# A change to a kernel

A Trainium2 kernel in raw Bass. Each change is traced through the code before it is run; then its result is given, and at the end why.

## The inputs

From the reference program:

~~~python
D_MODEL = 1024
BATCH = 1
SEQ = 256
DEPTH = 2
A_HEADS = 4
A_KEY_DIM = 128
A_VAL_DIM = 128
A_KEY_WIDTH = A_HEADS * A_KEY_DIM
A_WIDTH = A_HEADS * A_VAL_DIM
HGRN_CHUNK = 64
B_WIDTH = D_MODEL - A_WIDTH
B_BLOCKS = 8
B_BLOCK_DIM = B_WIDTH // B_BLOCKS
B_CONV = 4
RG_C = 8.0
C_HEADS = 16
C_HEAD_DIM = D_MODEL // C_HEADS
Q_BLOCK = 128
D_FF = 2816
FFN_CONV = 3
EPS = 1e-6
N_EVEN = (DEPTH + 1) // 2
N_ODD = DEPTH // 2
EVEN_SIZES = (A_KEY_WIDTH, A_KEY_WIDTH, A_WIDTH, A_WIDTH, B_WIDTH, B_WIDTH)
EVEN_IN = sum(EVEN_SIZES)
ODD_SIZES = (D_MODEL, D_MODEL, D_MODEL, C_HEADS)
ODD_IN = sum(ODD_SIZES)
N_MIXERS = 2
N_EVEN_2 = (DEPTH + 1) // 2
N_ODD_2 = DEPTH // 2
MLA_HEADS = 16
QK_NOPE = 64
QK_ROPE = 32
V_DIM = 64
Q_LORA = 384
KV_LORA = 256
MLA_IN = Q_LORA + KV_LORA + QK_ROPE
ROPE_THETA = 10000.0
NEG_INF = -1e30
S5_GROUP = 16
S5_GROUPS = D_MODEL // S5_GROUP
S5_STATE = 64
DT_MIN = 0.001
DT_MAX = 0.1
N_EXPERTS = 8
TOP_K = 2
D_FF_EXPERT = 3584
def setup_inputs(seed=0):
    out = dict(first_inputs(seed))
    for name, value in second_inputs(seed + 1).items():
        if name != "x":
            out[name + "_2"] = value
    return out
def setup_inputs(seed=0):
    import zlib
    import numpy as np
    out = dict(_drawn_inputs(seed))
    spreads = {}
    factors = {'hgrn_lb_logits': 4.924,
     'rg_ba': 8.0,
     'rg_bx': 8.0,
     'ffn_conv_b': 3.364,
     'mix_norm_2': 2.893,
     'mla_q_norm_2': 8.0,
     'mla_kv_norm_2': 5.224,
     's5_lambda_re_2': 64.0,
     's5_lambda_im_2': 26.824,
     's5_log_dt_2': 39.2,
     's5_b_re_2': 59.384,
     's5_b_im_2': 50.248,
     's5_c_re_2': 29.936,
     's5_c_im_2': 51.24,
     'ffn_norm_2': 3.825}
    for name, (base, spread) in spreads.items():
        noise = np.random.default_rng([zlib.crc32(name.encode()), seed]).standard_normal(out[name].shape)
        drawn = base * np.exp(spread * noise) if base else spread * noise
        out[name] = __import__('jax').numpy.asarray(drawn.astype(out[name].dtype))
    for name, factor in factors.items():
        out[name] = (out[name] * factor).astype(out[name].dtype)
    return out
~~~

## The kernel

This version passes the check below. Parts that the changes do not touch are left out, as marked.

~~~python
from contextlib import ExitStack
import numpy as np
import concourse.bass as bass
from concourse import mybir
P = 128
T = 256
D = 1024
KD = D // P
HEADS = 16
HD = D // HEADS
ROPE = 32
EPS = 1e-6
# ... lines 13 to 29 left out
WORK = 4
# ... lines 31 to 72 left out
TILE0, _t = {}, 0
for _name in LINEAR_ORDER:
    TILE0[_name] = _t
# ... lines 76 to 81 left out
NORMS = [("n0", 8), ("n1", 8), ("n2", 8), ("n3", 8), ("n4", 8), ("n5", 8), ("n6", 8), ("n7", 8),
         ("m0", 8), ("mq", 3), ("mkv", 2), ("m1", 8), ("m2", 8), ("m3", 8), ("mf", 8)]
NORM_NO = {n: i for i, (n, _) in enumerate(NORMS)}
SQ0, _t = {}, 0
for _name, _c in NORMS:
    SQ0[_name] = _t
    _t += _c
PRE = ("n0", "n2", "n4", "n6", "m0", "mq", "mkv", "m1", "m2", "m3", "mf")
H0, Y0, _h, _t = {}, {}, 0, 0
for _name, _c in NORMS:
    if _name in PRE:
        H0[_name] = _h
        _h += _c
# ... lines 95 to 100 stand in the diff
_t = 0
for _name, _c in [("norm_gains", 64), ("lb_logits", 12), ("hgrn_norm", 4), ("rg_conv_w", 16),
                  ("rg_conv_b", 4), ("rg_ba", 4), ("rg_bx", 4), ("rg_lambda", 4),
                  ("ffn_conv_w", 2 * 3 * 2 * FF_TILES), ("ffn_conv_b", 2 * 2 * FF_TILES),
                  ("mix_norm", 16), ("ffn_norm", 16), ("final_norm", 8), ("q_norm", 3),
# ... lines 106 to 116 left out
class Order:
    def __init__(self, eng, sem):
        self.eng, self.sem, self.n = eng, sem, 0
# ... lines 120 to 123 left out
    def wait(self, n=None):
        self.eng.wait_ge(self.sem, self.n if n is None else n)
def build_program(nc, a):
    ctx = ExitStack()
    with ctx:
        def sb(name, shape, dt=F32):
            return ctx.enter_context(nc.sbuf_tensor(name, shape, dt))
        def sem(name):
            return ctx.enter_context(nc.semaphore(name))
        slots = [sb(f"slot{i}", [P, SLOT]) for i in range(SLOTS)]
        xT = sb("xT", [P, KD, T])
        hT = sb("hT", [P, KD, T])
        sq = sb("sq", [P, KD, T])
        yT = sb("yT", [P, KD, T])
        mixT = sb("mixT", [P, KD, T])
        proj = sb("proj", [P, 20, T])
# ... lines 140 to 147 left out
        ones = sb("ones", [P, P])
        rms = sb("rms", [P, T])
        rstd = sb("rstd", [P, T])
        stat = sb("stat", [P, HEADS, 9])
        tiny = sb("tiny", [P, 24, 8])
        idx = sb("idx", [P, 2, 8], mybir.dt.uint32)
        col = sb("col", [P, 32])
# ... lines 155 to 161 left out
        before = cst[:, CST["before"]:CST["before"] + P]
        pair_row = cst[:, CST["pair"]:CST["pair"] + PAIRS]
        iota8 = cst[:, CST["iota8"]:CST["iota8"] + 8]
        def v(name, i, n=1):
            return vec[:, VEC[name] + i:VEC[name] + i + n]
        def part(start, tiles=1):
            return scr[:, start * T:(start + tiles) * T]
        ps = ctx.enter_context(nc.psum_tensor("ps", [P, 8, 512], F32))
        def acc(i):
            return ps[:, i // 2, (i % 2) * T:(i % 2) * T + T]
        def work(i):
            return ps[:, 4 + i % WORK, 0:T]
# ... lines 174 to 177 left out
        def sum_of(name):
            return ps[:, 4, 0:T] if name in ("n3", "n7") else acc(0)
# ... lines 180 to 195 left out
        x_turned = sem("x_turned")
        x_ready = sem("x_ready")
        h_ready = sem("h_ready")
        y_scaled = sem("y_scaled")
# ... lines 200 to 205 stand in the diff
        tile_taken = sem("tile_taken")
        up_ready = sem("up_ready")
        gate_init = sem("gate_init")
        gate_conv = sem("gate_conv")
# ... lines 210 to 216 left out
        hg = {n: sem("hg_" + n) for n in (
            "forget", "logf", "bcum", "decay", "exps", "gated", "vturned", "vtaken", "scores",
            "scopied", "masked", "kturned", "ktaken", "upd", "state", "out", "outtaken", "total",
            "root", "lbdiff", "lbexp")}
# ... lines 221 to 227 stand in the diff
            "astep", "cstep", "kcopied", "kernel", "aturned", "ataken", "bu", "rotated", "turned", "sums", "state", "y", "ysum", "z")}
        rt = {n: sem("rt_" + n) for n in (
            "logits", "sums", "root", "diff", "exp", "comb", "spread", "taken", "diag", "hturned", "weights")}
        fin = {n: sem("fin_" + n) for n in ("tokens", "root", "row", "rowtaken", "ytaken", "yeready")}
# ... lines 232 to 249 left out
        cum, fz, fa = (scr[0:HEADS, i * T:(i + 1) * T] for i in range(3))
        negc = scr[0:HEADS, 4 * T:4 * T + 3 * P]
        mraw = part(0, 6).rearrange("p (a n) -> p a n", a=6)
# ... lines 253 to 295 left out
        def _(sp):
# ... lines 297 to 302 left out
            for name in STREAM:
# ... lines 304 to 316 left out
                if name == "ffn2":
                    sp.wait_ge(x_ready, 6 * KD)
# ... lines 319 to 338 left out
        def _(pool):
            pool.memset(ones[:, :], 1.0).then_inc(cleared, 1)
# ... lines 341 to 352 left out
                pool.tensor_tensor(sv, sv, ss[q % 2], ALU.subtract).then_inc(s5["phase"], 1)
# ... lines 354 to 363 left out
        def _(act):
            own = Order(act, act_own)
            def squares(name, src, ready, first, at_=0):
                for c in range(dict(NORMS)[name]):
                    act.wait_ge(ready, first + c + 1)
                    act.activation(sq[:, at_ + c], src[:, c], ACT.Square).then_inc(sq_ready, 1)
            def root(name):
                n = NORM_NO[name]
                act.wait_ge(sum_ready, n + 1)
                if n:
                    act.wait_ge(rstd_ready, n)
                act.activation(rms[:, :], sum_of(name), ACT.Sqrt, bias=EPS,
                               scale=1.0 / (P * dict(NORMS)[name])).then_inc(rms_ready, 1)
# ... lines 377 to 382 stand in the diff
                src = (ps[:, 2 + n % 2, 0:T] if phase == "s5_in" else
                       even_tile(i) if phase == "even_in" else work(n))
                act.activation(dst, src, func, **kw).then_inc(tile_taken, 1)
            def post_linear_norm(phase, name):
                for i in range(KD + 1):
                    if i < KD:
                        take(phase, i, yT[:, i])
                    if i:
                        act.wait_ge(tile_taken, TILE0[phase] + i)
                        act.activation(sq[:, i - 1], yT[:, i - 1], ACT.Square).then_inc(sq_ready, 1)
                root(name)
            def post_ffn_norm(no, name):
                for i in range(KD):
                    act.wait_ge(acc_ready, no * KD + i // 2 * 2 + 2)
                    act.activation(sq[:, i], acc(i), ACT.Square).then_inc(sq_ready, 1)
                root(name)
            def hgrn_rglru():
# ... lines 400 to 404 left out
                def outputs(b):
# ... lines 406 to 408 left out
                    act.activation(sq[:, 2 * b:2 * b + 2].rearrange("p a n -> p (a n)"),
                                   ps[:, 2 + b, :], ACT.Square).then_inc(hg["outtaken"], 1)
# ... lines 411 to 420 left out
                act.activation(en, bc, ACT.Exp, scale=-1.0).then_inc(hg["exps"], 1)
# ... lines 422 to 443 left out
                act.activation(rm, rm, ACT.Sqrt).then_inc(rg["root"], 1)
                take("even_in", 16, proj[:, 12], ACT.Sigmoid)
                for b in range(2):
                    act.wait_ge(hg["scores"], b + 1)
# ... lines 448 to 455 left out
                for b in range(2):
                    act.wait_ge(hg["total"], b + 1)
                    act.activation(rr[:, b * 512:(b + 1) * 512], ps[:, 4 + b, :], ACT.Sqrt, bias=EPS,
                                   scale=1.0 / P).then_inc(hg["root"], 1)
                for i in range(22, 24):
                    take("even_in", i, proj[:, i - 4], ACT.Gelu_apprx_tanh)
            def attention(kind):
                n0 = at0[kind]
                p0 = n0 // 2
                def exponents(h):
                    act.wait_ge(at["max"], n0 + h + 1)
                    if h >= 4:
                        act.wait_ge(at["pturned"], n0 + h - 3)
# ... lines 469 to 471 left out
                    act.activation(pbuf[h % 4][:, P:3 * P], ps[:, 4 + h % 4, P:3 * P], ACT.Exp,
                                   bias=stat[:, h, 4:5], scale=scale_of[kind],
                                   accum_out=stat[:, h, 6:7]).then_inc(at["exp"], 1)
                def turned(p):
                    act.wait_ge(at["pturned"], n0 + 2 * p + 1)
                    if p >= 2:
                        act.wait_ge(at["out"], p0 + p - 1)
                    act.activation(pTs[2 * p % 4], ps[:, 2, 0:3 * P], ACT.Copy
                                   ).then_inc(at["eventaken"], 1)
                def mixed(p):
                    act.wait_ge(at["out"], p0 + p + 1)
                    act.activation(mixT[:, p], ps[:, p % 2, 0:T], ACT.Copy).then_inc(mix_ready, 1)
                exponents(0)
                exponents(1)
                for p in range(HEADS // 2):
                    if p + 1 < HEADS // 2:
                        exponents(2 * p + 2)
                        exponents(2 * p + 3)
                    turned(p)
# ... lines 491 to 505 stand in the diff
                own.mark(act.activation(fa, fz, ACT.Abs))
                own.wait()
# ... lines 508 to 516 stand in the diff
                def hidden(j, f, i):
                    n = f + FT0[phase]
                    if phase == "moe":
                        act.wait_ge(up_ready, 2 * n + 1)
                        act.activation(gbuf[j % 4], pair(j, 0), ACT.Silu).then_inc(gate_act, 1)
                        return
                    act.wait_ge(up_scaled, 2 * n + 1)
                    if not conv:
                        act.activation(gbuf[j % 4], gnorm[j % 2], ACT.Silu).then_inc(gate_act, 1)
# ... lines 526 to 531 left out
                    act.activation(gbuf[j % 4], gnorm[j % 2], ACT.Identity, bias=bias, scale=tap
# ... lines 533 to 537 left out
                    act.activation(vbuf[j % 4], vnorm[j % 2], ACT.Identity, bias=bias_v,
                                   scale=tap_v).then_inc(val_init, 1)
# ... lines 540 to 547 left out
            def s5_parameters(k):
# ... lines 549 to 551 left out
                act.wait_ge(s5["angle"], 1)
                act.activation(s5p[:, MAG], s5p[:, LA], ACT.Exp).then_inc(s5["mag"], 1)
                act.activation(s5p[:, SIN], s5p[:, RED], ACT.Sin).then_inc(s5["trig"], 1)
                own.mark(act.activation(s5p[:, ABS], s5p[:, RED], ACT.Abs))
                own.wait()
# ... lines 557 to 565 stand in the diff
                act.wait_ge(at["reduced"], 1)
                act.activation(sin, red, ACT.Sin).then_inc(at["trig"], 1)
                own.mark(act.activation(mag_, red, ACT.Abs))
                own.wait()
                act.activation(cos, mag_, ACT.Sin, scale=-1.0, bias=float(np.pi / 2)
                               ).then_inc(at["trig"], 1)
                root("mkv")
                for i in range(8):
                    take("mla_uq", i, proj[:, i])
                for i in range(8, 12):
                    take("mla_uq", i, qpe_raw[:, i - 8])
                for i in range(8):
                    take("mla_uk", i, proj[:, 8 + i])
                take_values(4)
# ... lines 580 to 582 left out
            def s5_mixer():
                pre_norm("m2")
                def steps(q):
                    if q:
                        act.wait_ge(s5["phase"], q)
                    for j in range(4):
                        act.activation(sv[:, j], pair_row, ACT.Copy,
                                       scale=s5p[:, PHI2, 4 * q + j:4 * q + j + 1]
# ... lines 591 to 608 left out
                for b in range(4):
                    act.wait_ge(s5["bturned"], b + 1)
                    act.activation(vtok[:, b // 2, (b % 2) * 512:(b % 2) * 512 + 512],
                                   ps[:, 4 + b, :], ACT.Copy).then_inc(s5["btaken"], 1)
# ... lines 613 to 615 left out
                for b in range(4):
                    act.wait_ge(s5["aturned"], b + 1)
                    act.activation(aT[:, b // 2, b % 2 * 4:b % 2 * 4 + 4].rearrange(
                        "p q n -> p (q n)"), ps[:, 4 + b, :], ACT.Copy).then_inc(s5["ataken"], 1)
                for q in range(KD):
                    n = TILE0["s5_in"] + q
                    act.wait_ge(tile_ready, n + 1)
                    act.activation(split(proj[:, q]), whole(ps[:, 2 + n % 2, 0:T]), ACT.Copy
                                   ).then_inc(tile_taken, 1)
# ... lines 625 to 634 left out
            def take_tokens(half):
# ... lines 636 to 645 left out
                if half:
                    for g in range(2):
                        act.activation(col[:, g:g + 1], col[:, 24 + g:25 + g], ACT.Sqrt,
                                       bias=col[:, 26 + g:27 + g], scale=1.0 / D).then_inc(rt["root"], 1)
# ... lines 650 to 659 left out
            def experts():
                act.wait_ge(mo["flag"], 1)
                with act.If(act.value_load(crowded[0:1, 0:1], min_val=0, max_val=1) == 1):
                    for b in range(4):
                        act.wait_ge(rt["spread"], b + 1)
                        act.activation(mixT[:, 2 * b:2 * b + 2].rearrange("p a n -> p (a n)"),
                                       ps[:, b, :], ACT.Copy).then_inc(rt["taken"], 1)
                    for b in range(4):
                        act.wait_ge(rt["hturned"], b + 1)
                        for c in (2 * b, 2 * b + 1):
                            act.activation(hT[:, c], ps[:, 4 + b, c % 2 * T:c % 2 * T + T], ACT.Copy,
                                           scale=v("ffn_norm", 8 + c)).then_inc(rt["taken"], 1)
                    feed_forward("moe", False)
                    act.activation(stat[:, 0, 0:1], ones[:, 0:1], ACT.Sqrt)
                with act.Else():
# ... lines 675 to 677 left out
                    act.activation(ysum[:, 5:8], ps[:, 1, 0:3 * CAP].rearrange("p (a n) -> p a n", a=3),
                                   ACT.Copy).then_inc(fin["ytaken"], 1)
# ... lines 680 to 682 left out
            def router():
# ... lines 684 to 690 left out
                act.activation(tiny[:, GA:GA + 1, 0:2], tiny[:, GA:GA + 1, 0:2], ACT.Exp
                               ).then_inc(rt["exp"], 1)
            def final_norm():
                for g in range(2):
                    for half in range(2):
# ... lines 696 to 701 left out
                        if half == 0:
                            own.mark(act.activation(col[:, 28 + g:29 + g], col[:, 24 + n:25 + n],
                                                    ACT.Copy, bias=EPS, scale=1.0 / D))
                    own.wait()
                    act.activation(col[:, 4 + g:5 + g], col[:, 25 + 2 * g:26 + 2 * g], ACT.Sqrt,
                                   bias=col[:, 28 + g:29 + g], scale=1.0 / D).then_inc(fin["root"], 1)
# ... lines 708 to 713 left out
            own.mark(act.activation(tiny[:, SPE, 0:4], tiny[:, SPA, 0:4], ACT.Exp, scale=-1.0))
            own.wait()
            act.activation(tiny[:, SPL, 0:4], tiny[:, SPE, 0:4], ACT.Ln, bias=1.0
                           ).then_inc(rg["softplus"], 1)
# ... lines 718 to 734 stand in the diff
            experts()
            final_norm()
        @block.tensor
        def _(pe):
            def need(phase, u):
                n = UNIT0[phase] + u
                pe.wait_ge(slot_loaded[n % SLOTS], LOADED[n])
                return slots[n % SLOTS]
            def total(name, at_=0):
                tiles = dict(NORMS)[name]
                if NORM_NO[name]:
                    pe.wait_ge(rms_ready, NORM_NO[name])
                for c in range(tiles):
# ... lines 748 to 753 stand in the diff
                per = UNIT_TILES if k == KD else tiles
                for i in some or range(tiles):
                    n = TILE0[phase] + i
                    if i % per == 0 or some:
                        w = need(phase, i // per)
                    if n >= ring:
                        pe.wait_ge(tile_taken, n - ring + 1)
                    for c in range(k):
                        if i == 0:
                            pe.wait_ge(ready, first + c + 1)
                        o = ((i % per) * k + c) * P
                        m = pe.matmul(ps[:, bank0 + n % ring, 0:T], w[:, o:o + P], src[:, c],
                                      start=c == 0, stop=c == k - 1, skip_group_check=True)
                    m.then_inc(tile_ready, 1)
                    if i % per == per - 1 or i == tiles - 1:
                        pe.wait_ge(tile_ready, n + 1)
                        pe.sem_inc(slot_free, 1)
            def feed_forward(phase):
# ... lines 772 to 797 left out
                if phase == "ffn2":
                    pe.wait_ge(tile_taken, TILE0["mla_o"] + KD)
                for c in range(KD):
                    pe.wait_ge(h_ready, H0[LATE[phase]] + c + 1)
# ... lines 802 to 819 left out
                pe.wait_ge(acc_ready, KD * (list(FFN).index(phase) + 1))
                pe.sem_inc(slot_free, 1)
            def hgrn_rglru():
                tiles = LINEAR["even_in"][0]
                def project(i):
                    if i % UNIT_TILES == 0:
                        project.w = need("even_in", i // UNIT_TILES)
                    if i >= 2:
                        pe.wait_ge(tile_taken, i - 1)
                    for c in range(KD):
                        if i == 0:
                            pe.wait_ge(h_ready, H0["n0"] + c + 1)
# ... lines 832 to 834 left out
                    m.then_inc(tile_ready, 1)
                    if i % UNIT_TILES == UNIT_TILES - 1 or i == tiles - 1:
                        pe.wait_ge(tile_ready, i + 1)
                        pe.sem_inc(slot_free, 1)
                def turn_values():
                    pe.wait_ge(tile_taken, 8)
# ... lines 841 to 846 left out
                def turn_keys():
                    pe.wait_ge(hg["gated"], 2)
                    for n in range(16):
                        if n % 4 == 0:
                            pe.wait_ge(hg["vtaken"], n // 4 + 1)
# ... lines 852 to 855 left out
                def updates():
                    pe.wait_ge(hg["ktaken"], 4)
                    for c in range(3):
                        for h in range(A_HEADS):
                            m = pe.matmul(ps[:, 1 + c, h * P:(h + 1) * P], kt[:, 4 * h + c, :],
                                          vt[:, 4 * h + c, :], start=True, stop=True,
                                          skip_group_check=True)
                        m.then_inc(hg["upd"], 1)
                def gate_products(j):
# ... lines 865 to 867 left out
                    for k in range(2):
                        pe.matmul(gate(j, k), rgw[:, k, j, :], xc[:, j], start=True, stop=True,
                                  skip_group_check=True).then_inc(rg["product"], 1)
                def scores():
                    pe.wait_ge(hg["gated"], 3)
                    pe.wait_ge(hg["state"], 9)
                    for n in range(16):
                        t = slice(n * CHUNK, (n + 1) * CHUNK)
                        m = pe.matmul(ps[0:CHUNK, n // 8, (n % 8) * CHUNK:(n % 8 + 1) * CHUNK],
                                      kd[:, t], qd[:, t], start=True, stop=True,
                                      skip_group_check=True)
                        if n % 8 == 7:
                            m.then_inc(hg["scores"], 1)
                def outputs(b):
                    pe.wait_ge(hg["masked"], 1)
                    for c in range(NCHUNK):
                        for h in (2 * b, 2 * b + 1):
# ... lines 885 to 887 left out
                            m = pe.matmul(o, vt[:, n, :], sc[:, t], start=True, stop=c == 0,
                                          skip_group_check=True)
                            if c:
                                k = (c - 1) * 512 + h * P
                                m = pe.matmul(o, st[:, k:k + P], qd[:, t], start=False, stop=True,
                                              skip_group_check=True)
                    m.then_inc(hg["out"], 1)
                def head_sums(b):
                    pe.wait_ge(rg["gates"], 2 * RG_TILES)
                    pe.wait_ge(hg["outtaken"], 2 * b + 2)
                    pe.matmul(ps[:, 4 + b, :], ones[:, :],
                              sq[:, 2 * b:2 * b + 2].rearrange("p a n -> p (a n)"), start=True,
                              stop=True, skip_group_check=True).then_inc(hg["total"], 1)
# ... lines 901 to 919 left out
            def attention(kind, products):
                n0 = at0[kind]
                p0 = n0 // 2
                def scores(p):
                    if p >= 2:
                        pe.wait_ge(at["exp"], n0 + 2 * p - 2)
                    heads = (2 * p, 2 * p + 1)
                    products(heads)
                    for h in heads:
# ... lines 929 to 931 left out
                        m.then_inc(at["scores"], 1)
                def turn(h):
                    pe.wait_ge(at["prob"], n0 + h + 1)
# ... lines 935 to 952 left out
                pe.wait_ge(at["vtaken"], 4 if kind == "fox" else 8)
# ... lines 954 to 962 left out
            def head_products(heads):
                for qb in range(2):
                    for h in heads:
                        r = HD * (h % 2)
                        pe.matmul(ps[:, 4 + h % 4, qb * P:(2 * qb + 1) * P],
                                  proj[r:r + HD, h // 2, qb * P:(qb + 1) * P],
                                  proj[r:r + HD, 8 + h // 2, 0:(qb + 1) * P], start=qb == 0,
                                  stop=False, skip_group_check=True)
            def values(phase, src, k, n0):
                units = len(phase_units(phase))
                for half in range(2):
                    if half < units:
                        w = need(phase, half)
                    for g in range(2):
                        for c in range(k):
                            o = c * 512 if units == 2 else c * D + half * 512
                            m = pe.matmul(ps[:, 2 * g + half, :], src[:, c, g * P:(g + 1) * P],
                                          w[:, o:o + 512], start=c == 0, stop=c == k - 1,
                                          skip_group_check=True)
                        m.then_inc(at["vtile"], 1)
                    if units == 2 or half == 1:
# ... lines 984 to 996 stand in the diff
                def products(heads):
                    head_products(heads)
                    for h in heads:
                        one = cst[0:HEADS, CST["ident"] + h:CST["ident"] + h + 1]
                        pe.matmul(ps[:, 4 + h % 4, 0:3 * P], one.to_broadcast([HEADS, P]), negc,
# ... lines 1002 to 1009 stand in the diff
                          ).then_inc(at["poscol"], 1)
                total("mkv", 3)
                linear("mla_uq", mnorm, h_ready, H0["mq"])
                linear("mla_uk", mnorm[:, 3:5], h_ready, H0["mkv"])
                pe.wait_ge(tile_taken, TILE0["mla_uk"] + 8)
                for i in range(5):
                    if i >= WORK:
                        pe.wait_ge(at["roped"], i - WORK + 1)
                    pe.matmul(work(i), rot, qpe_raw[:, i] if i < 4 else mraw[:, 5], start=True,
                              stop=True, skip_group_check=True).then_inc(at["turned"], 1)
                values("mla_uv", mnorm[:, 3:5], 2, 4)
                pe.wait_ge(at["roped"], 5)
                def products(heads):
                    head_products(heads)
                    for qb in range(2):
                        for h in heads:
                            r = ROPE * (h % 4)
                            pe.matmul(ps[:, 4 + h % 4, qb * P:(2 * qb + 1) * P],
                                      proj[r:r + ROPE, 16 + h // 4, qb * P:(qb + 1) * P],
                                      kpe[r:r + ROPE, 0:(qb + 1) * P], start=False, stop=False,
                                      skip_group_check=True)
                attention("mla", products)
                linear("mla_o", mixT, mix_ready, mix0["mla_o"])
            def s5_mixer():
# ... lines 1034 to 1036 left out
                def inputs(q):
                    pe.wait_ge(tile_taken, TILE0["s5_in"] + q + 1)
# ... lines 1039 to 1049 left out
                def outputs(q):
# ... lines 1051 to 1053 left out
                    for j in range(4):
                        k = 32 * j
                        pe.matmul(ps[k:k + 32, q % 2, 0:PAIRS], k0T[k:k + 32, q, :],
                                  proj[k:k + 32, q, 0:PAIRS], start=True, stop=False,
                                  skip_group_check=True)
                    pe.wait_ge(s5["state"], q + 1)
                    for w, a, b, n in ((caT, 1, PAIRS, PAIRS - 1), (cT, PAIRS, T, PAIRS)):
                        for i, (r, x) in enumerate(terms):
                            for j in range(4):
                                k = 32 * j
                                m = pe.matmul(ps[k:k + 32, q % 2, a:b], w[:, r, q, k:k + 32],
                                              x[:, j, 0:n], start=False, stop=i == 3,
                                              skip_group_check=True)
# ... lines 1067 to 1123 left out
            def router():
                pe.wait_ge(tile_taken, TILE0["s5_glu"] + 2 * KD)
                for c in range(KD):
                    m = pe.matmul(ps[:, 6 + c // 4, c % 4 * P:c % 4 * P + P],
                                  v("final_norm", c).to_broadcast([P, P]), ident, start=True, stop=True,
                                  skip_group_check=True)
# ... lines 1130 to 1133 left out
                pe.matmul(ps[:, 3, 0:16], before, both, start=True, stop=False,
                          skip_group_check=True)
                for k in (8, 16):
                    pe.matmul(ps[:, 3, k:k + 8], ones[:, :], sel[:, 0], start=False, stop=k == 8,
                              skip_group_check=True)
                pe.matmul(ps[:, 3, 16:24], ones[:, :], sel[:, 1], start=False, stop=True,
                          skip_group_check=True).then_inc(mo["pos"], 1)
# ... lines 1141 to 1144 left out
            def experts_dense():
# ... lines 1146 to 1155 left out
                for c in range(KD):
                    for g in range(2):
                        m = pe.matmul(ps[:, 4 + c // 2, c % 2 * T + g * P:c % 2 * T + (g + 1) * P],
                                      vtok[:, g, c * P:(c + 1) * P], mixd[g], start=True, stop=True,
                                      skip_group_check=True)
# ... lines 1161 to 1163 left out
                for b in range(4):
                    pe.matmul(ps[:, b, 0:1], ident, mask[:, 0:1], start=True, stop=False,
                              skip_group_check=True)
# ... lines 1167 to 1196 left out
            def experts_gathered():
                def gather(e, bank0):
                    pe.wait_ge(mo["pick"], 2 * e + 2)
                    for b in range(2):
                        for k in range(4):
                            c = 4 * b + k
                            for g in range(2):
                                for s in range(0, P, STRIP):
                                    m = pe.matmul(ps[s:s + STRIP, bank0 + b, k * CAP:(k + 1) * CAP],
                                                  vtok[:, g, c * P + s:c * P + s + STRIP],
                                                  pick[:, g], start=g == 0, stop=g == 1,
                                                  skip_group_check=True)
# ... lines 1209 to 1226 left out
                def spread(e, n, bank):
                    pe.matmul(ps[:, bank, :], place[:, n // 2 * P:n // 2 * P + P],
                              ye[:, n % 2 * 512:n % 2 * 512 + 512], start=True, stop=True,
                              skip_group_check=True).then_inc(mo["spread"], 1)
# ... lines 1231 to 1297 left out
            for c in range(KD):
                for g in range(2):
                    m = pe.transpose(acc(c)[:, g * P:(g + 1) * P],
                                     xin[:, g * D + c * P:g * D + (c + 1) * P], ident)
                m.then_inc(x_turned, 1)
            pe.wait_ge(x_ready, KD)
# ... lines 1304 to 1318 stand in the diff
            router()
            experts()
        @block.vector
        def _(dve):
            own = Order(dve, dve_own)
            def step(instruction):
                own.mark(instruction)
                own.wait()
            def scale_tile(name, c, src, dst, gain):
                dve.scalar_tensor_tensor(out=dst, in0=src, scalar=gain, in1=rstd[:, :],
                                         op0=ALU.mult, op1=ALU.mult
                                         ).then_inc(h_ready if name in H0 else y_scaled, 1)
            def gain_tile(name, c, gain, i0, dst=hT):
                dve.wait_ge(x_ready, (X_VERSION[name] - 1) * KD + c + 1)
                dve.tensor_scalar(dst[:, c], xT[:, c], v(gain, i0 + c), None, ALU.mult
                                  ).then_inc(h_ready, 1)
            def reciprocal(name):
                n = NORM_NO[name]
                dve.wait_ge(rms_ready, n + 1)
                dve.reciprocal(rstd[:, :], rms[:, :]).then_inc(rstd_ready, 1)
                dve.wait_ge(rstd_ready, n + 1)
            def pre_norm(name, src, dst, gain, i0):
# ... lines 1341 to 1353 stand in the diff
                    if c:
                        dve.wait_ge(y_scaled, Y0[name] + c)
                        dve.tensor_tensor(xT[:, c - 1], xT[:, c - 1], yT[:, c - 1], ALU.add
                                          ).then_inc(x_ready, 1)
            def hgrn_rglru():
                def convolve(j):
                    dve.wait_ge(tile_taken, 8 + j + 1)
# ... lines 1361 to 1369 left out
                for h in range(A_HEADS):
                    dve.wait_ge(tile_taken, h + 1)
# ... lines 1372 to 1392 left out
                for b in range(4):
                    dve.wait_ge(hg["vturned"], b + 1)
                    dve.tensor_copy(vt[:, 4 * b:4 * b + 4, :].rearrange("p a n -> p (a n)"),
                                    ps[0:CHUNK, b, :]).then_inc(hg["vtaken"], 1)
# ... lines 1397 to 1416 left out
                dve.wait_ge(tile_taken, 16)
# ... lines 1418 to 1425 left out
                dve.wait_ge(rg["root"], 1)
# ... lines 1427 to 1432 left out
                for h in range(A_HEADS):
                    t = slice(h * T, (h + 1) * T)
                    dve.wait_ge(hg["root"], h // 2 + 1)
# ... lines 1436 to 1440 left out
                for j in range(RG_TILES):
                    dve.wait_ge(tile_taken, 20 + j + 1)
                    dve.tensor_tensor(mixT[:, 4 + j], gi_[:, j], proj[:, 16 + j], ALU.mult
                                      ).then_inc(mix_ready, 1)
            def attention(kind):
                n0 = at0[kind]
                p0 = n0 // 2
                def maximum(h):
                    dve.wait_ge(at["scores"], n0 + h + 1)
# ... lines 1450 to 1455 left out
                def normalize(h):
                    dve.wait_ge(at["exp"], n0 + h + 1)
                    step(dve.reciprocal(stat[:, h, 7:9], stat[:, h, 5:7]))
                    dve.tensor_scalar(pbuf[h % 4][:, 0:P], pbuf[h % 4][:, 0:P], stat[:, h, 7:8],
                                      None, ALU.mult)
                    dve.tensor_scalar(pbuf[h % 4][:, P:3 * P], pbuf[h % 4][:, P:3 * P],
                                      stat[:, h, 8:9], None, ALU.mult).then_inc(at["prob"], 1)
                def turned(p):
                    dve.wait_ge(at["pturned"], n0 + 2 * p + 2)
# ... lines 1465 to 1468 left out
                for p in range(HEADS // 2):
                    maximum(2 * p)
                    maximum(2 * p + 1)
                    if p:
                        turned(p - 1)
                    normalize(2 * p)
# ... lines 1475 to 1480 stand in the diff
                one = cst[0:HEADS, CST["time"] + T // 2 + 1:CST["time"] + T // 2 + 2]
                dve.tensor_tensor_scan(cum, one.to_broadcast([HEADS, T]), fz, 0.0, ALU.mult, ALU.add
                                       ).then_inc(at["c"], 1)
                dve.wait_ge(at["c"], 1)
# ... lines 1485 to 1490 stand in the diff
                if phase in LATE:
                    reciprocal(LATE[phase])
                def taps(k, f, half):
                    return vec[:, bass.ds(
# ... lines 1495 to 1598 left out
            def s5_step(src, dst, done, r):
                t1, t2 = (wide(x) for x in spare)
                x, y, op = ((src[0], src[1], ALU.subtract), (src[1], src[0], ALU.add))[r]
# ... lines 1602 to 1604 left out
                dve.wait_ge(s5[done], r + 1)
            def s5_input_step(r):
                s5_step([bbar[:, k] for k in range(2)], [abar[:, k] for k in range(2)], "astep", r)
            def s5_output_step(r):
                tiles = [[x[:, k].rearrange("p q n -> p (q n)").rearrange("p (t c) -> p t c", c=32)
# ... lines 1610 to 1616 stand in the diff
                dve.wait_ge(at["poscol"], 1)
                step(dve.tensor_scalar(ang, acc(2), v("inv_freq", 0), None, ALU.mult))
                reduce_angle(red, ang, turns).then_inc(at["reduced"], 1)
                pre_norm("mkv", mraw[:, 3:5], mnorm[:, 3:5], "kv_norm", 0)
                dve.wait_ge(at["trig"], 2)
                for i in range(5):
# ... lines 1623 to 1625 left out
                    own.mark(dve.tensor_tensor(tmp[:, 0], qpe_raw[:, i] if i < 4 else mraw[:, 5], cos,
                                               ALU.mult))
                    step(dve.tensor_tensor(tmp[:, 1], work(i), sin, ALU.mult))
# ... lines 1629 to 1631 left out
                for c in range(KD):
                    dve.wait_ge(tile_taken, TILE0["mla_o"] + c + 1)
                    dve.tensor_tensor(xT[:, c], xT[:, c], yT[:, c], ALU.add).then_inc(x_ready, 1)
# ... lines 1635 to 1637 left out
            def add_accumulated(no):
                for c in range(KD):
                    dve.wait_ge(acc_ready, no * KD + c // 2 * 2 + 2)
                    dve.tensor_tensor(xT[:, c], xT[:, c], acc(c), ALU.add).then_inc(x_ready, 1)
            def s5_mixer():
# ... lines 1643 to 1688 left out
                for c in range(KD):
                    dve.wait_ge(tile_taken, TILE0["s5_glu"] + 2 * c + 2)
                    step(dve.tensor_tensor(mixT[:, c], mixT[:, c], sq[:, c], ALU.mult))
                    dve.tensor_tensor(xT[:, c], xT[:, c], mixT[:, c], ALU.add).then_inc(x_ready, 1)
# ... lines 1693 to 1697 left out
            def router():
# ... lines 1699 to 1701 left out
                dve.tensor_copy(col[:, 8:24], ps[:, 2, 0:16]).then_inc(rt["sums"], 1)
# ... lines 1703 to 1853 left out
            step(dve.reciprocal(tiny[:, LREC, 0:4], tiny[:, LSUM, 0:4]))
# ... lines 1855 to 1863 left out
                              ).then_inc(rg["rate"], 1)
            for c in range(KD):
                dve.wait_ge(x_turned, c // 2 * 2 + 2)
                dve.tensor_copy(xT[:, c], acc(c)).then_inc(x_ready, 1)
# ... lines 1868 to 1879 stand in the diff
            feed_forward("ffn2", False)
            add_accumulated(2)
            s5_mixer()
            router()
# ... lines 1884 to 1891 left out
    out, at = np.zeros((len(sizes), P, max(sizes)), w.dtype), 0
# ... lines 1893 to 2000 left out
~~~

## The check

Each version is built for the chip and then run in the instruction-level simulator with its race detector on. The run must end, and the outputs must be finite and agree with the reference within bounds. A version can fail by a data race, a semaphore race, a deadlock, NaN or inf, wrong values, a read of memory that it has not written, or a refusal by the build. The simulator fills memory that was never written with NaN and refuses most reads of bytes that still belong to an earlier tile.

## Change 1, to the kernel above

~~~diff
--- before.py
+++ after.py
@@ -95,6 +95,7 @@
     else:
         Y0[_name] = _t
         _t += _c
+PRESUMMED = ("n1", "n3", "n5", "n7")
 LATE = {"ffn0": "n2", "ffn1": "n6", "ffn2": "m1"}
 X_VERSION = {"n0": 1, "n2": 2, "n4": 3, "n6": 4, "m0": 5, "m1": 6, "m2": 7, "m3": 8, "mf": 9}
 VEC = {}
@@ -200,6 +201,7 @@
         up_scaled = sem("up_scaled")
         sq_ready = sem("sq_ready")
         sum_ready = sem("sum_ready")
+        presummed = sem("presummed")
         rms_ready = sem("rms_ready")
         rstd_ready = sem("rstd_ready")
         tile_ready = sem("tile_ready")
@@ -221,7 +223,7 @@
         rg = {n: sem("rg_" + n) for n in (
             "softplus", "rate", "conv", "product", "gates", "decay", "square", "root")}
         at = {n: sem("at_" + n) for n in (
-            "flog", "fbias", "logsig", "c", "vtile", "vtaken", "scores", "max", "exp", "prob",
+            "flog", "fscaled", "rcol", "rcoltaken", "fbias", "logsig", "c", "vtile", "vtaken", "scores", "max", "exp", "prob",
             "pturned", "eventaken", "oddtaken", "out", "posrow", "poscol", "reduced", "trig", "turned", "roped")}
         s5 = {n: sem("s5_" + n) for n in (
             "dt", "angle", "mag", "trig", "bbar", "bturned", "btaken", "steps", "turns", "phase", "sincos",
@@ -377,6 +379,15 @@
             def pre_norm(name):
                 squares(name, xT, x_ready, (X_VERSION[name] - 1) * KD)
                 root(name)
+            def late_norm(name, gain, i0, table=None):
+                for c in range(KD):
+                    act.wait_ge(x_ready, (X_VERSION[name] - 1) * KD + c + 1)
+                    act.activation(hT[:, c], xT[:, c], ACT.Copy, scale=v(gain, i0 + c)
+                                   ).then_inc(h_ready, 1)
+                    act.activation(sq[:, c], xT[:, c], ACT.Square).then_inc(sq_ready, 1)
+                root(name)
+                if table:
+                    act.activation(stat[:, 0, 0:1], ones[:, 0:1], table)
             def take(phase, i, dst, func=ACT.Copy, **kw):
                 n = TILE0[phase] + i
                 act.wait_ge(tile_ready, n + 1)
@@ -491,15 +502,16 @@
                     if p:
                         mixed(p - 1)
                 mixed(HEADS // 2 - 1)
-            def take_values(n0):
+            def take_values(n0, scale=None):
                 for i in range(4):
                     act.wait_ge(at["vtile"], n0 + i + 1)
                     half, g = divmod(i, 2)
                     act.activation(vtok[:, g, half * 512:half * 512 + 512], ps[:, 2 * g + half, :],
-                                   ACT.Copy).then_inc(at["vtaken"], 1)
+                                   ACT.Copy, scale=1.0 if scale is None else scale[:, g:g + 1]
+                                   ).then_inc(at["vtaken"], 1)
             def fox():
-                act.wait_ge(at["flog"], 1)
-                act.activation(fz, acc(2)[0:HEADS], ACT.Identity,
+                act.wait_ge(at["fscaled"], 1)
+                act.activation(fz, fz, ACT.Identity,
                                bias=vec[0:HEADS, VEC["fox_bias"]:VEC["fox_bias"] + 1]
                                ).then_inc(at["fbias"], 1)
                 act.wait_ge(at["fbias"], 1)
@@ -508,9 +520,8 @@
                 own.mark(act.activation(fa, fa, ACT.Exp, scale=-1.0))
                 own.wait()
                 act.activation(fa, fa, ACT.Ln, bias=1.0).then_inc(at["logsig"], 1)
-                for i in range(16):
-                    take("odd_qk", i, proj[:, i], ACT.Copy, scale=HD ** -0.5 if i < KD else 1.0)
-                take_values(0)
+                act.wait_ge(at["rcoltaken"], 2)
+                take_values(0, col)
                 attention("fox")
             def feed_forward(phase, conv):
                 layer = {"ffn0": 0, "ffn1": 1}.get(phase, 0)
@@ -557,9 +568,7 @@
                 act.activation(s5p[:, COS], s5p[:, ABS], ACT.Sin, scale=-1.0,
                                bias=float(np.pi / 2)).then_inc(s5["trig"], 1)
             def mla():
-                pre_norm("m0")
-                for i in range(6):
-                    take("mla_in", i, mraw[:, i])
+                late_norm("m0", "mix_norm", 0)
                 squares("mq", mraw, tile_taken, TILE0["mla_in"])
                 squares("mkv", mraw[:, 3:5], tile_taken, TILE0["mla_in"] + 3, at_=3)
                 root("mq")
@@ -718,17 +727,18 @@
             pre_norm("n0")
             hgrn_rglru()
             post_linear_norm("even_out", "n1")
-            pre_norm("n2")
+            late_norm("n2", "norm_gains", 16, ACT.Gelu_apprx_tanh)
             feed_forward("ffn0", True)
             post_ffn_norm(0, "n3")
-            pre_norm("n4")
+            late_norm("n4", "norm_gains", 32)
             fox()
             post_linear_norm("odd_out", "n5")
-            pre_norm("n6")
+            late_norm("n6", "norm_gains", 48, ACT.Gelu_apprx_tanh)
             feed_forward("ffn1", True)
             post_ffn_norm(1, "n7")
             mla()
             pre_norm("m1")
+            act.activation(stat[:, 0, 0:1], ones[:, 0:1], ACT.Silu)
             feed_forward("ffn2", False)
             s5_mixer()
             router()
@@ -748,6 +758,31 @@
                     pe.wait_ge(sq_ready, SQ0[name] + max(c, 1) + 1)
                     m = pe.matmul(sum_of(name), ones[:, :], sq[:, at_ + c], start=c == 0,
                                   stop=c == tiles - 1, skip_group_check=True)
+                m.then_inc(sum_ready, 1)
+            def presummed_total(name):
+                pe.wait_ge(rms_ready, NORM_NO[name])
+                pe.wait_ge(presummed, PRESUMMED.index(name) + 1)
+                pe.matmul(sum_of(name), ones[:, :], sq[:, 0], start=True, stop=False,
+                          skip_group_check=True)
+                pe.wait_ge(sq_ready, SQ0[name] + KD)
+                pe.matmul(sum_of(name), ones[:, :], sq[:, KD - 1], start=False, stop=True,
+                          skip_group_check=True).then_inc(sum_ready, 1)
+            def linear_and_total(phase, name):
+                n = TILE0[phase]
+                w = need(phase, 0)
+                pe.wait_ge(tile_taken, n - WORK + 1)
+                pe.wait_ge(rms_ready, NORM_NO[name])
+                for c in range(KD + 2):
+                    if c < KD:
+                        pe.wait_ge(h_ready, H0[name] + c + 1)
+                        m = pe.matmul(work(n), w[:, c * P:(c + 1) * P], hT[:, c], start=c == 0,
+                                      stop=c == KD - 1, skip_group_check=True)
+                        if c == KD - 1:
+                            m.then_inc(tile_ready, 1)
+                    if c >= 2:
+                        pe.wait_ge(sq_ready, SQ0[name] + c - 1)
+                        m = pe.matmul(sum_of(name), ones[:, :], sq[:, c - 2], start=c == 2,
+                                      stop=c == KD + 1, skip_group_check=True)
                 m.then_inc(sum_ready, 1)
             def linear(phase, src, ready, first, some=None, ring=WORK, bank0=4):
                 tiles, k = LINEAR[phase]
@@ -984,13 +1019,19 @@
                         pe.wait_ge(at["vtile"], n0 + 2 * half + 2)
                         pe.sem_inc(slot_free, 1)
             def fox():
+                linear_and_total("odd_qk", "n4")
                 for c in range(KD):
-                    pe.wait_ge(h_ready, H0["n4"] + c + 1)
                     m = pe.matmul(acc(2)[0:HEADS], wf[:, c, :], hT[:, c], start=c == 0,
                                   stop=c == KD - 1, skip_group_check=True)
                 m.then_inc(at["flog"], 1)
-                linear("odd_qk", hT, h_ready, H0["n4"])
-                pe.wait_ge(at["fbias"], 1)
+                linear("odd_qk", hT, h_ready, H0["n4"], range(1, 3))
+                pe.wait_ge(rstd_ready, NORM_NO["n4"] + 1)
+                for g in range(2):
+                    pe.matmul(ps[:, 0, g:g + 1], rstd[0:1, g * P:(g + 1) * P], ones[0:1, 0:1],
+                              start=True, stop=True, skip_group_check=True).then_inc(at["rcol"], 1)
+                linear("odd_qk", hT, h_ready, H0["n4"], range(3, 16))
+                pe.wait_ge(at["fscaled"], 1)
+                pe.wait_ge(at["rcoltaken"], 2)
                 values("odd_v", hT, KD, 0)
                 pe.wait_ge(tile_taken, TILE0["odd_qk"] + 16)
                 pe.wait_ge(at["c"], 2)
@@ -1002,8 +1043,8 @@
                                   start=False, stop=False, skip_group_check=True)
                 attention("fox", products)
             def mla():
-                total("m0")
-                linear("mla_in", hT, h_ready, H0["m0"])
+                linear_and_total("mla_in", "m0")
+                linear("mla_in", hT, h_ready, H0["m0"], range(1, 6))
                 total("mq")
                 pe.wait_ge(at["posrow"], 2)
                 pe.matmul(acc(2), onesrow, posf, start=True, stop=True, skip_group_check=True
@@ -1304,15 +1345,14 @@
             total("n0")
             hgrn_rglru()
             linear("even_out", mixT, mix_ready, mix0["even_out"])
-            total("n1")
+            presummed_total("n1")
             feed_forward("ffn0")
-            total("n3")
-            total("n4")
+            presummed_total("n3")
             fox()
             linear("odd_out", mixT, mix_ready, mix0["odd_out"])
-            total("n5")
+            presummed_total("n5")
             feed_forward("ffn1")
-            total("n7")
+            presummed_total("n7")
             mla()
             feed_forward("ffn2")
             s5_mixer()
@@ -1341,13 +1381,15 @@
                 reciprocal(name)
                 for c in range(dict(NORMS)[name]):
                     scale_tile(name, c, src[:, c], dst[:, c], v(gain, i0 + c))
-            def post_norm(name, i0, src=None, late=None):
+            def post_norm(name, i0, src=None):
+                for c in range(1, KD - 1):
+                    dve.wait_ge(sq_ready, SQ0[name] + c + 1)
+                    m = dve.tensor_tensor(sq[:, 0], sq[:, 0], sq[:, c], ALU.add)
+                    if c < KD - 2:
+                        step(m)
+                m.then_inc(presummed, 1)
                 reciprocal(name)
-                for c in range(KD + 2 if late else KD + 1):
-                    if late and c >= 2:
-                        gain_tile(late, c - 2, "norm_gains", i0 + 8)
-                    if c > KD:
-                        continue
+                for c in range(KD + 1):
                     if c < KD:
                         scale_tile(name, c, yT[:, c] if src is None else src(c), yT[:, c],
                                    v("norm_gains", i0 + c))
@@ -1475,6 +1517,23 @@
                     normalize(2 * p + 1)
                 turned(HEADS // 2 - 1)
             def fox():
+                def take_tile(i):
+                    n = TILE0["odd_qk"] + i
+                    dve.wait_ge(tile_ready, n + 1)
+                    dve.scalar_tensor_tensor(out=proj[:, i], in0=work(n),
+                                             scalar=HD ** -0.5 if i < KD else 1.0, in1=rstd[:, :],
+                                             op0=ALU.mult, op1=ALU.mult).then_inc(tile_taken, 1)
+                reciprocal("n4")
+                take_tile(0)
+                dve.wait_ge(at["flog"], 1)
+                dve.tensor_tensor(fz, acc(2)[0:HEADS], rstd[0:HEADS, :], ALU.mult
+                                  ).then_inc(at["fscaled"], 1)
+                for i in range(1, 3):
+                    take_tile(i)
+                for g in range(2):
+                    dve.wait_ge(at["rcol"], g + 1)
+                    dve.tensor_copy(col[:, g:g + 1], ps[:, 0, g:g + 1]).then_inc(at["rcoltaken"], 1)
+                take_tile(3)
                 dve.wait_ge(at["logsig"], 1)
                 step(dve.scalar_tensor_tensor(out=fz, in0=fz, scalar=0.0, in1=fa, op0=ALU.min,
                                               op1=ALU.subtract))
@@ -1485,6 +1544,8 @@
                 dve.tensor_scalar(negc[:, 0:P], cum[:, 0:P], -1.0, None, ALU.mult)
                 dve.tensor_scalar(negc[:, P:3 * P], cum, -1.0, None, ALU.mult
                                   ).then_inc(at["c"], 1)
+                for i in range(4, 16):
+                    take_tile(i)
                 attention("fox")
             def feed_forward(phase, conv):
                 layer = {"ffn0": 0, "ffn1": 1}.get(phase, 0)
@@ -1610,7 +1671,12 @@
                           for k in range(2)] for x in (cT, caT)]
                 s5_step(tiles[0], tiles[1], "cstep", r)
             def mla():
-                pre_norm("m0", xT, hT, "mix_norm", 0)
+                reciprocal("m0")
+                for i in range(6):
+                    n = TILE0["mla_in"] + i
+                    dve.wait_ge(tile_ready, n + 1)
+                    dve.tensor_tensor(mraw[:, i], work(n), rstd[:, :], ALU.mult
+                                      ).then_inc(tile_taken, 1)
                 dve.tensor_copy(posf, pos_i[:, :]).then_inc(at["posrow"], 1)
                 dve.memset(onesrow, 1.0).then_inc(at["posrow"], 1)
                 pre_norm("mq", mraw, mnorm, "q_norm", 0)
@@ -1868,12 +1934,11 @@
             pre_norm("n0", xT, hT, "norm_gains", 0)
             dve.wait_ge(cleared, 2)
             hgrn_rglru()
-            post_norm("n1", 8, late="n2")
+            post_norm("n1", 8)
             feed_forward("ffn0", True)
             post_norm("n3", 24, acc)
-            pre_norm("n4", xT, hT, "norm_gains", 32)
             fox()
-            post_norm("n5", 40, late="n6")
+            post_norm("n5", 40)
             feed_forward("ffn1", True)
             post_norm("n7", 56, acc)
             mla()
~~~

### Trace

1. The diff, hunk by hunk.
- `PRESUMMED`, semaphores `presummed`, `fscaled`, `rcol` and `rcoltaken` are added.
- ACT gains `late_norm`: it writes `hT` and `sq`, increments `h_ready` and `sq_ready`, then runs `root` and an optional table activation into `stat[:, 0, 0:1]`.
- `take_values` gains a per-partition scale from `col`. ACT `fox` starts from `fz` after `fscaled` and no longer takes `odd_qk`.
- ACT `mla` drops its six takes. The main sequence uses `late_norm` for n2, n4, n6, m0, plus a Silu table activation.
- PE gains `presummed_total` (sq[0], sq[7]) and `linear_and_total` (work bank plus `sum_of`).
- PE `fox` reorders: combined tile 0, forget logits in `acc(2)`, tiles 1-2, two transposes of `rstd` into `ps[:, 0, g]`, tiles 3-15, values. PE `mla` likewise takes tile 0 with the sum.
- DVE `post_norm` adds sq[1..6] into sq[0] and loses `late`. DVE `fox` takes 16 tiles, scales `fz` and copies the columns. DVE `mla` takes six tiles.

2. `post_norm` presum. Trip c=1 waits `sq_ready` at SQ0+2, covering sq[0] and sq[1]. c=3 waits SQ0+4. c=6 waits SQ0+7 and is the last. Trips 1..5 go through `step(m)`, so each read-after-write on sq[0] has a semaphore. The sixth carries `m.then_inc(presummed, 1)`. PE waits `PRESUMMED.index(name) + 1`, then SQ0+8 for sq[7]. All eight squares are summed once. The next writer of sq is ACT after `x_ready`, which follows y_scaled, rstd and `sum_ready`, so PE has finished reading.

3. Does `linear_and_total("odd_qk", "n4")` overwrite `acc(1)` while DVE scales it for n3? `sum_of("n4")` is `acc(0)`, bank 0, shared with `acc(1)`. The old `total` waited `max(c, 1) + 1` squares. The new first sum matmul, at c=2, waits only SQ0+1. But the same trip has already run `pe.wait_ge(h_ready, H0[name] + c + 1)`, value H0+3, which needs x tile 2 and hence `y_scaled` for tiles 0..2. Both halves of bank 0 are read by then; that wait closes it. m0 after n7 has the same numbers.

4. The work bank in that function: could tile 0 land in bank 4, where n3's sum sits? `pe.wait_ge(rms_ready, NORM_NO[name])` covers ACT's read of it, and `tile_taken` n-3 covers the ring. The trips are c=0,1 projection only, c=2..7 both, c=8,9 sum only; sq[0]..sq[7] are each used once. The two open groups sit in different banks.

5. `h_ready` and `tile_taken` now have two incrementing engines. n0 comes from DVE, then n2, n4, n6, m0 from ACT, then mq from DVE. ACT's n2 increments follow `x_ready`, which lies behind PE's consumption of n0. DVE's mq increments follow `rms_ready`, behind PE's total for mq, which PE issues after waiting for all eight m0 increments. For `tile_taken`, odd_qk and mla_in are wholly DVE's and each boundary passes through PE. No mixed count is found.

6. Deadlock in fox. PE: tile 0, logits, tiles 1-2 (they need tile_taken of the previous phase only), `rstd_ready`, two columns, tile 3, tile 4 (needs take 0), tile 7 (needs take 3), tile 8 (needs take 4). DVE: take 0, fscaled, takes 1-2, columns, take 3, then `logsig`, which ACT gives after `fscaled` without PE. Takes 4-15 follow. The queues advance.

7. Values. hT is now x·gain without rstd. Q and K tiles get rstd in `scalar_tensor_tensor`, with only one PSUM input. Logits get `rstd[0:HEADS, :]`. V has tokens on partitions: `rstd[0:1, g*P:(g+1)*P]` as stationary with `ones[0:1, 0:1]` gives a [128,1] column for token g*128+p. ACT multiplies by `scale[:, g:g+1]`. The mathematics holds, and mla_in is scaled by rstd per token column.

8. The column transposes:
`pe.matmul(ps[:, 0, g:g + 1], ...).then_inc(at["rcol"], 1)` for g=0,1, and on DVE
`dve.wait_ge(at["rcol"], g + 1)` then `dve.tensor_copy(col[:, g:g + 1], ps[:, 0, g:g + 1])`.
Both columns lie in bank 0, all four quadrants. For g=0 DVE waits for rcol ≥ 1, which the first matmul alone satisfies. Nothing makes that read wait for the second matmul, which writes ps[:, 0, 1] in the same bank; nor does PE wait on `rcoltaken` between the two. The first place where PE waits `rcoltaken` is before `values`.
Does an earlier DVE wait cover it? take_tile(2) waits for tile_ready of tile 2, which PE issues before either column matmul. No cover. The PE write for g=1 and the DVE read for g=0 are therefore unordered. The Trainium skill's PSUM page states that a TensorE write and a VectorE read of one bank and quadrant collide even at disjoint columns. The kernel's other waits respect this: `x_turned, c // 2 * 2 + 2` and `acc_ready, no * KD + c // 2 * 2 + 2` wait for both halves of a bank.

9. How likely is an actual overlap? DVE must first finish take_tile(2) on 256 columns, while the two one-column matmuls follow tile 2 quickly. A check by simulated times alone could miss it; a check by ordering would not.

10. Remaining places. `values` writes banks 0-3 after fscaled and both rcoltaken, so bank 0 and `acc(2)` are free. In mla, DVE's last take reads `rstd` before `reciprocal("mq")` overwrites it on the same in-order engine; squares for tiles 0..4 are waited through ACT, tile 5's read is not. That is a write after a read in queue order, a lesser risk. `mraw` reads by ACT follow `tile_taken` first+c+1. DVE's own reads of `mraw` tiles 0 to 4 follow `rms_ready`, which lies behind those squares. The table activations write `stat[:, 0, 0:1]` when no attention is using it. Other users of `scr` and `proj` within the feed-forward stand in omitted lines.

11. Weighing. Arithmetic, counts and queue progress close. The one open access is bank 0 in fox: DVE's first column read against PE's second column write, with no semaphore between them. A refusal as a PSUM bank conflict is the forecast; the doubt is whether the detector judges by order or by overlap in time.

Verdict before the run: it fails with a data race (chance of passing: 36 in 100).

### Result

The version failed with a data race.

~~~text
PsumBankConflict: PSUM bank conflict (core 0): DVE READ(ps) and the earlier PE WRITE(ps) both use PSUM bank 0, partitions 0-31, and nothing orders them: the earlier instruction is PE instruction #960 and engine DVE is only synchronized with PE instructions through #959.
Prior Instruction I-2814 :  PE Matmult out=[dt.float32@ps_set+1:[[4096, 128], [1, 1]]] in=[dt.float32@ones_set:[[128, 1], [1, 1]], dt.float32@rstd_set+128:[[256, 1], [1, 128]]] start_tensor_calc=True stop_tensor_calc=True tile_size=(32, 128) tile_position=(0, 0)  update:S[at_rcol]++1
Current Instruction I-18705 : DVE TensorCopy wait:S[at_rcol]>=1 out=[dt.float32@col_set:[[32, 128], [1, 1]]] in=[dt.float32@ps_set:[[4096, 128], [1, 1]]]  update:S[at_rcoltaken]++1
~~~

## Trying a fix

Step 8 found this fault. PE instruction #960 is the second column product, I-2814 (`rstd_set+128`, written to `ps_set+1`); the DVE copy I-18705 waits only for `at_rcol` >= 1, which orders it through #959, the first product. Both columns use bank 0.

~~~diff
--- before.py
+++ after.py
@@ -1532,5 +1532,5 @@
                     take_tile(i)
                 for g in range(2):
-                    dve.wait_ge(at["rcol"], g + 1)
+                    dve.wait_ge(at["rcol"], 2)
                     dve.tensor_copy(col[:, g:g + 1], ps[:, 0, g:g + 1]).then_inc(at["rcoltaken"], 1)
                 take_tile(3)
~~~

A count of 2 needs both PE products, so neither copy can meet a write to bank 0. PE issues both without waiting for `rcoltaken`, so the stronger wait closes no cycle, and `values` still waits for both copies before it writes bank 0. No count changes. The remaining risk is a second fault hidden behind the first, in the later norms, the latent attention or lines left out. Chance of passing: 80 in 100.

The patched version failed with a data race.

~~~text
RaceCondition: Single-core race (core 0)
WRITE(rstd) without proper synchronization with prior op READ(rstd) which is DVE instruction #637, but this WRITE is only synchronized with DVE instructions through #636.
Prior Instruction I-19305 : DVE TensorTensor wait:S[tile_ready]>=62 out=[dt.float32@scr_set+1280:[[9728, 128], [1, 256]]] in=[dt.float32@ps_set+2560:[[4096, 128], [1, 256]], dt.float32@rstd_set:[[256, 128], [1, 256]]] op=AluOpType.mult  update:S[tile_taken]++1
Current Instruction I-19309 : DVE Reciprocal wait:S[rms_ready]>=10 out=[dt.float32@rstd_set:[[256, 128], [1, 256]]] in=[dt.float32@rms_set:[[256, 128], [1, 256]]]  update:S[rstd_ready]++1
~~~

### A second try, on top of the first

The first fault is gone and a second, which it hid, now shows: the write after a read of `rstd` that step 10 called a lesser risk. I-19305, DVE instruction #637, is the sixth take of `mla_in`: 24 + 8 + 16 + 8 tiles come before, so its `tile_ready` count is 56 + 6 = 62. I-19309 is `reciprocal("mq")`, whose `rms_ready` wait is 9 + 1 = 10. That wait reaches back through the squares of `mraw` tiles 0 to 2 only, and the message grants order through #636, the fifth take. Change 1 set it off by moving the takes to DVE. A repair must wait for the sixth take's own completion; one `tile_taken` wait behind the loop does. In `fox`, PE's wait for `TILE0["odd_qk"] + 16` ahead of the scores already covers the sixteen takes.

~~~diff
--- before.py
+++ after.py
@@ -1678,4 +1678,5 @@
                     dve.tensor_tensor(mraw[:, i], work(n), rstd[:, :], ALU.mult
                                       ).then_inc(tile_taken, 1)
+                dve.wait_ge(tile_taken, TILE0["mla_in"] + 6)
                 dve.tensor_copy(posf, pos_i[:, :]).then_inc(at["posrow"], 1)
                 dve.memset(onesrow, 1.0).then_inc(at["posrow"], 1)
~~~

The wait is for at least 62, which only the sixth take completes, so every read of `rstd` in the loop is over before the reciprocal writes it. DVE waits for its own issued work, so no cycle arises. The next increments of `tile_taken`, for `mla_uq`, need `mnorm`, which DVE writes after this wait, so the count is not mixed. What remains is a third fault further on; most of the code behind this point is unchanged. Chance of passing: 84 in 100.

The patched version passed the check.

The run confirms that both waits together pass the check; no run was made on a chip. The first wait orders both products before either copy, and the second supplies the completion wait that the check asked for; whether a chip would go wrong without the second wait was not shown. It gives up the overlap of the first column copy with the second product, and it holds the `posf` copy until the sixth take is done. The last try's "tiles 0 to 2 only" is false: ACT runs `squares("mkv", ...)` before `root("mq")`, so the `rms_ready` wait reaches back through tile 4.

## Why change 1 failed

The Trainium skill's PSUM page gives the first rule: two engines are kept apart by bank and quadrant, not by address. Before the change no column products existed here, since `hT` already carried `rstd`.

The second rule is that a write after a read by two compute instructions of DVE needs a wait for the read's completion or an explicit drain between them, because the check does not take queue order as enough. Before the change ACT took the `mla_in` tiles without reading `rstd`, and DVE read it in `scale_tile`, whose `h_ready` counts PE waited for before it produced the tiles.

On a chip, an overlap would raise `PSUM_COLLISION`, and the reader mostly gets wrong data. Whether the two accesses would overlap in time there was not run.

The trace in hindsight. The forecast was right, and step 8 decided it. The first message settles the doubt in steps 9 and 11 about order or overlap in time: it reports that "nothing orders them".

Step 10 saw the second fault as well: ACT's squares cover `mraw` tiles 0 to 4, and tile 5's read of `rstd` is covered by queue order only. It called this a lesser risk, but the check refused it once the first fault was gone. Step 11's "The one open access is bank 0 in fox" therefore counted one too few. The patched version closes both. Step 10 left the omitted lines open.

To carry over. When several small matmuls write different columns of one PSUM bank and another engine reads them one by one, check that each read is ordered against every write to that bank and quadrant, not only against the write of its own column: either the read waits for the last write, or the next write waits for the read. When a change moves the reads of a buffer to another loop, check that the buffer's next writer waits for the last of them, on the same engine too.
